# A change to a kernel

A Trainium2 kernel in raw Bass. Each change is traced through the code before it is run; then its result is given, and at the end why.

## The inputs

From the reference program:

~~~python
D_MODEL = 2048
BATCH = 1
SEQ = 256
DEPTH = 2
GRID_W = 64
CTX_LEN = 256
N_MIXERS = 2
MIXER_MLA = 0
MIXER_FOURIER = 1
N_MLA_LAYERS = (DEPTH + 1) // 2
N_FNO_LAYERS = DEPTH // 2
N_HEADS = 16
Q_LORA = 512
KV_LORA = 512
QK_NOPE = 128
QK_ROPE = 64
V_DIM = 128
ROPE_BASE = 10000.0
Q_BLOCK = 128
SM_SCALE = (QK_NOPE + QK_ROPE) ** -0.5
FNO_GROUPS = 8
FNO_GROUP_DIM = D_MODEL // FNO_GROUPS
D_FF = 5632
CONV_W = 3
NORM_EPS = 1e-6
N_MOD = 6
kernel_name = "hybrid_mla_fnet_convffn_dit"
_drawn_inputs = setup_inputs
def setup_inputs(seed: int = 0) -> dict:
    key = jax.random.key(seed)
    ks = jax.random.split(key, 20)
    nrm = jax.random.normal
    f32 = jnp.float32
    D = D_MODEL
    return {
        "x": nrm(ks[0], (BATCH, SEQ, D), f32),
        "c": nrm(ks[1], (BATCH, D), f32),
        "ctx": nrm(ks[2], (BATCH, CTX_LEN, D), f32),
        "c_ctx": nrm(ks[3], (D,), f32),
        "ada_w": nrm(ks[4], (DEPTH, D, N_MOD * D), f32) * D ** -0.5,
        "ada_b": nrm(ks[5], (DEPTH, N_MOD * D), f32) * 0.02,
        "norm1_g": 1.0 + 0.02 * nrm(ks[6], (DEPTH, D), f32),
        "norm2_g": 1.0 + 0.02 * nrm(ks[7], (DEPTH, D), f32),
        "mla_w_dqkv": nrm(ks[8], (N_MLA_LAYERS, D, Q_LORA + KV_LORA + QK_ROPE), f32) * D ** -0.5,
        "mla_q_norm_g": 1.0 + 0.02 * nrm(ks[9], (N_MLA_LAYERS, Q_LORA), f32),
        "mla_kv_norm_g": 1.0 + 0.02 * nrm(ks[10], (N_MLA_LAYERS, KV_LORA), f32),
        "mla_w_uq": nrm(ks[11], (N_MLA_LAYERS, Q_LORA, N_HEADS * (QK_NOPE + QK_ROPE)), f32) * Q_LORA ** -0.5,
        "mla_w_ukv": nrm(ks[12], (N_MLA_LAYERS, KV_LORA, N_HEADS * (QK_NOPE + V_DIM)), f32) * KV_LORA ** -0.5,
        "mla_w_o": nrm(ks[13], (N_MLA_LAYERS, N_HEADS * V_DIM, D), f32) * (N_HEADS * V_DIM) ** -0.5,
        "fno_w": nrm(ks[14], (N_FNO_LAYERS, D, D), f32) * D ** -0.5,
        "ffn_w_up": nrm(ks[15], (DEPTH, D, 2 * D_FF), f32) * D ** -0.5,
        "ffn_conv_w": nrm(ks[16], (DEPTH, CONV_W, 2 * D_FF), f32) * CONV_W ** -0.5,
        "ffn_conv_b": nrm(ks[17], (DEPTH, 2 * D_FF), f32) * 0.02,
        "ffn_w_down": nrm(ks[18], (DEPTH, D_FF, D), f32) * D_FF ** -0.5,
        "final_norm_g": 1.0 + 0.02 * nrm(ks[19], (D,), f32),
    }
def setup_inputs(seed=0):
    import zlib
    import numpy as np
    out = dict(_drawn_inputs(seed))
    spreads = {}
    factors = {'norm1_g': 6.941,
     'norm2_g': 2.841,
     'mla_q_norm_g': 8.0,
     'mla_kv_norm_g': 8.0,
     'ffn_conv_b': 3.589,
     'final_norm_g': 2.922}
    for name, (base, spread) in spreads.items():
        noise = np.random.default_rng([zlib.crc32(name.encode()), seed]).standard_normal(out[name].shape)
        drawn = base * np.exp(spread * noise) if base else spread * noise
        out[name] = __import__('jax').numpy.asarray(drawn.astype(out[name].dtype))
    for name, factor in factors.items():
        out[name] = (out[name] * factor).astype(out[name].dtype)
    return out
~~~

## The kernel

This version passes the check below. Parts that the changes do not touch are left out, as marked.

~~~python
from contextlib import ExitStack
import numpy as np
import concourse.bass as bass
from concourse import mybir
P = 128
D = 2048
KT = D // P
SEQ = 256
NTOK = 2 * SEQ
HEADS = 16
LORA = 512
LT = LORA // P
ROPE = 64
VD = 128
SM_SCALE = (128 + ROPE) ** -0.5
EPS = 1e-6
# ... lines 17 to 21 left out
RING = 4
# ... lines 23 to 30 left out
QUARTERS = 4
# ... lines 32 to 34 left out
C_KR = 4 * QUARTERS
C_HEAD = C_KR + 2
N_HEAD = 2 * HEADS
C_WO = C_HEAD + N_HEAD
# ... lines 39 to 50 left out
def backbone(nc, xT, ctxT, cond, ada_late, ada_b, gains, lat_gains, early_w, weights, conv, consts, rope,
# ... lines 52 to 55 left out
    with es:
        base = -(-nc.sbuf_base // 64) * 64
        room = nc.sbuf_usable_end - base
        es.enter_context(nc.sbuf_tensor("arena", [P, (room - 64) // 4], f32))
# ... lines 60 to 82 left out
        sq = place("sq", [P, NTOK])
# ... lines 84 to 163 left out
        bank = [es.enter_context(nc.psum_tensor(f"bank{i}", [P, 512], f32)) for i in range(8)]
        sem = lambda name: es.enter_context(nc.semaphore(name))
        raw_in = [sem(f"raw_in{s}") for s in range(RING)]
        ada_in = [sem(f"ada_in{s}") for s in range(ARING)]
        early_in = [sem(f"early_in{s}") for s in range(EARLY_RING)]
        x_in, ctx_in = [[sem(f"{n}_in{r}") for r in range(4)] for n in ("x", "ctx")]
        cond_in, const_in, small_in, conv_in, dft_in = (
            sem(n) for n in ("cond_in", "const_in", "small_in", "conv_in", "dft_in"))
        stored = sem("stored")
        hi_done, lo_done, chunk_used = sem("hi_done"), sem("lo_done"), sem("chunk_used")
        silu_c_done, silu_zero, silu_ready, ada_used, early_used = (
            sem("silu_c_done"), sem("silu_zero"), sem("silu_ready"), sem("ada_used"), sem("early_used"))
        rows_out, rows_turned = sem("rows_out"), sem("rows_turned")
        ada_rows, ada_turned = sem("ada_rows"), sem("ada_turned")
        acc_cleared, ada_summed, mod_done, scl_done = (
            sem("acc_cleared"), sem("ada_summed"), sem("mod_done"), sem("scl_done"))
        sq_done, sqt_done, norm_summed, var_done, std_done, rstd_done = (
            sem(n) for n in ("sq_done", "sqt_done", "norm_summed", "var_done", "std_done", "rstd_done"))
        sq0_done, lat_sq, lat_done, xr_done = sem("sq0_done"), sem("lat_sq"), sem("lat_done"), sem("xr_done")
        pre_done, h_hi_done, h_ready = sem("pre_done"), sem("h_hi_done"), sem("h_ready")
        lat_pre, lat_hi, lat_ready = sem("lat_pre"), sem("lat_hi"), sem("lat_ready")
# ... lines 185 to 192 stand in the diff
        s_done, negmax_done, exp_done, rinv_done, diag_done = (
            sem(n) for n in ("s_done", "negmax_done", "exp_done", "rinv_done", "diag_done"))
        t_done, pt_hi_done, pt_ready, o_done, o_hi_done, o_taken = (
            sem(n) for n in ("t_done", "pt_hi_done", "pt_ready", "o_done", "o_hi_done", "o_taken"))
        mid_done, left_done, silu_done, gated, a_hi_done, a_ready = (
            sem(n) for n in ("mid_done", "left_done", "silu_done", "gated", "a_hi_done", "a_ready"))
        dft_hi_done, dft_ready, ab_done, ab_hi_done, ab_ready, f_hi_done = (
            sem(n) for n in ("dft_hi_done", "dft_ready", "ab_done", "ab_hi_done", "ab_ready", "f_hi_done"))
        T_UP0, T_DFT = 4, 4 + 2 * FT
        T_UP1 = T_DFT + KT
        Y_WO, Y_FFN0 = 0, KT
        Y_FNO, Y_FFN1 = Y_FFN0 + 2 * KT, Y_FFN0 + 3 * KT
        NRM_KV, NRM_Q, NRM_L0F, NRM_L1, NRM_L1F, NRM_OUT = 2, 3, 4, 5, 6, 7
        H_L0F, H_L1, H_L1F, H_OUT = 32, 48, 64, 80
        SQ_ADDS = KT - 1
        FOURIER_AT = (5, 9, 13)
        PART_ADA = (0, 1, 4, 5)
        MOD_G2 = (MODS_EARLY + 4, MODS_EARLY + 8)
        def one(ap):
            return ap.rearrange("p o n -> p (o n)")
        def row(t, i):
# ... lines 214 to 220 left out
        def head_chunk(n):
            return C_HEAD + 3 + 2 * n
        def value_chunk(j):
            return head_chunk(2 * j - 2) + 1 if j else C_HEAD
        def rope_chunk(j):
            return head_chunk(2 * j - 1) if j else C_HEAD + 1
        def kq_chunk(m):
            return head_chunk(m - 1) + (m - 1) % 2 if m else C_HEAD + 2
# ... lines 229 to 231 left out
        def _(sp):
# ... lines 233 to 237 left out
            def follow_split(c, slot):
                if isinstance(c, int) and c + RING >= N_CHUNKS:
                    return
                sp.wait_ge(lo_done, c + 1)
# ... lines 242 to 271 left out
            follow_split(C_KR - RING, 0)
            follow_split(C_KR - RING + 1, 1)
# ... lines 274 to 276 left out
            for c in range(C_KR - RING + 2, C_HEAD + 7):
# ... lines 278 to 299 left out
            def ffn(c0, layer):
# ... lines 301 to 327 left out
                if layer == 0:
                    sp.wait_ge(chunk_used, c2)
# ... lines 330 to 347 left out
        def _(pool):
            def residual_squares(round_, after):
# ... lines 350 to 352 left out
                pool.tensor_copy(sq[:, 0:SEQ], sqt[:, 0, :]).then_inc(sq_done, 1)
                for m in range(1, KT - 1):
                    pool.wait_ge(sqt_done, t0 + m + 1)
                    pool.wait_ge(sq_done, a0 + m)
                    pool.tensor_tensor(sq[:, 0:SEQ], sq[:, 0:SEQ], sqt[:, m % 2, :], ALU.add).then_inc(sq_done, 1)
            residual_squares(0, (o_taken, 1 + HEADS))
            residual_squares(1, (norm_summed, NRM_L0F + 1))
            residual_squares(2, (norm_summed, NRM_L1 + 1))
            residual_squares(3, (norm_summed, NRM_L1F + 1))
        @block.scalar
        def _(act):
            def split(c, rounds):
                slot = rounds % RING
                act.wait_ge(raw_in[slot], 4 * (c - slot) + 16)
                if not (isinstance(c, int) and c < RING):
                    act.wait_ge(chunk_used, c - RING + 1)
                act.copy(w_hi[:, slot, :], raw[:, slot, :]).then_inc(hi_done, 1)
# ... lines 370 to 374 left out
            def std(k, cols):
                act.wait_ge(var_done, k)
                act.activation(rstd[:, 0:cols], rstd[:, 0:cols], ACT.Sqrt).then_inc(std_done, 1)
# ... lines 378 to 405 left out
                    split(4 * g + 1, 4 * g + 1)
                first_ready(g)
                for j in range(4):
                    first_hi(g, j)
                if g == QUARTERS - 1:
                    split(4 * g, 4 * g)
                    split(4 * g + 1, 4 * g + 1)
                split(4 * g + 2, 4 * g + 2)
                split(4 * g + 3, 4 * g + 3)
                for j in range(4, 2 * QK):
                    first_hi(g, j)
            def cq_square(t):
                act.wait_ge(chunk_used, C_KR - 2 + 2 * (t // 2))
                act.activation(cq_sq[:, t, :], cq_bank(t), ACT.Square).then_inc(lat_sq, 1)
            for t in range(LT):
                act.wait_ge(lat_done, t + 1)
                act.activation(acc0[:, t * NTOK:(t + 1) * NTOK], bank[t][:, :], ACT.Square).then_inc(lat_sq, 1)
            split(C_KR, C_KR)
            split(C_KR + 1, C_KR + 1)
            for t in range(LT):
                cq_square(t)
# ... lines 427 to 437 stand in the diff
                act.wait_ge(lat_pre, LT + m + 1)
                act.copy(cq_hi[:, m, :], cq[:, m, :]).then_inc(lat_hi, 1)
            def keys_turned():
                act.wait_ge(kr_step, 3)
                act.copy(kr_hi[0:ROPE, 0, :], kro[0:ROPE, :]).then_inc(kr_hi_done, 1)
                act.copy(kr_hi[ROPE:P, 1, :], kro[ROPE:P, :]).then_inc(kr_hi_done, 1)
            def v_high(j, e):
                act.wait_ge(*((chunk_used, value_chunk(j) + 1) if e else (v_done, j + 1)))
# ... lines 446 to 455 stand in the diff
                act.copy(qraw[:, :], bank[B_R][:, 0:SEQ]).then_inc(rq_taken, 1)
            def rope_high(j):
                act.wait_ge(rope_done, j + 1)
                act.copy(qr_hi[:, j % 2, :], tq[:, :]).then_inc(qr_hi_done, 1)
            def exps(n):
                for qt in range(2):
                    act.wait_ge(negmax_done, 2 * n + qt + 1)
                    act.activation(prob[:, qt, :], bank[4 + qt][:, :], ACT.Exp, bias=negmax[:, qt:qt + 1],
                                   accum_out=psum_row[:, qt:qt + 1]).then_inc(exp_done, 1)
            def diagonals(n):
                act.wait_ge(rinv_done, n + 1)
                for qt in range(2):
                    act.mul(diag[:, qt, :], ident, rinv[:, qt:qt + 1]).then_inc(diag_done, 1)
            def probs_high(n):
                for qt in range(2):
                    act.wait_ge(t_done, 2 * n + qt + 1)
                    act.copy(pt_hi[:, :, qt * P:(qt + 1) * P], bank[6 + qt][:, :].rearrange("p (t n) -> p t n", t=4))\
                        .then_inc(pt_hi_done, 1)
            def out_high(n):
                act.wait_ge(o_done, n + 1)
                act.copy(row(h_hi, n), bank[3][:, 0:SEQ]).then_inc(o_hi_done, 1)
            def head_split(c):
                if c <= C_WO + 3:
                    split(c, c)
            def ada_rows_out(b):
                act.wait_ge(ada_summed, b + 1)
                for n in range(ADA_BLOCKS[b][1]):
# ... lines 483 to 494 stand in the diff
            for n in range(HEADS):
                c, more, j = head_chunk(n), n + 1 < HEADS, n // 2 + 1
                diagonals(n)
                if n % 2 and more:
                    rope_take(j)
                if n:
                    out_high(n - 1)
                if n == HEADS // 2:
                    ada_rows_out(0)
                if n % 2:
                    head_split(c + 4)
                if more:
                    keys_high(n + 1)
                if n % 2 and more:
                    rope_high(j)
                if more:
                    queries_high(n + 1)
                if n % 2 == 0:
                    head_split(c + 4)
                probs_high(n)
# ... lines 515 to 522 left out
            def load_sqrt():
                act.activation(warm[:, :], ones[:, 0:1], ACT.Sqrt)
# ... lines 525 to 551 left out
            def ffn(c0, T0, P0, Y0, layer, after):
                def pair(c, T, Pn, f, j, s):
                    split(c + 4, c0)
                    split(c + 5, c0 + 1)
                    for g in range(2):
                        act.wait_ge(chunk_used, c + 2 * g + 2)
# ... lines 558 to 586 left out
                for c in range(c3 + 4, c3 + 28):
                    if c < N_CHUNKS:
                        split(c, c)
                    if 2 * (c - c3 - 4) >= 3 * (m + 1):
                        residual_square(Y0 + KT, 2 * layer + 1, (norm_summed, after), m)
                        m += 1
                for m in range(m, KT):
                    residual_square(Y0 + KT, 2 * layer + 1, (norm_summed, after), m)
# ... lines 595 to 616 left out
            square(C_FNO, Y_FNO, 2, (norm_summed, NRM_L1 + 1))
# ... lines 618 to 621 left out
        def _(dve):
            def split(c, slot):
                dve.wait_ge(hi_done, c + 1)
                dve.tensor_tensor(w_lo[:, slot, :], raw[:, slot, :], w_hi[:, slot, :].bitcast(f32), ALU.subtract)\
                    .then_inc(lo_done, 1)
# ... lines 627 to 634 left out
            def ada_step(b, k, e, a):
# ... lines 636 to 638 left out
                if isinstance(a, int) and a in (ADA_AT[B_DQKV], ADA_AT[B_HEADS]):
                    dve.tensor_scalar(acc[:, :], ada[:, slot, :], col, None, ALU.mult).then_inc(ada_used, 1)
                    return
                dve.wait_ge(ada_used, a - width + 1)
                dve.scalar_tensor_tensor(acc[:, :], ada[:, slot, :], col, acc[:, :], ALU.mult, ALU.add)\
                    .then_inc(ada_used, 1)
            def mods(b):
                first, n = ADA_BLOCKS[b]
                dve.wait_ge(ada_turned, b + 1)
                for i in range(n):
                    out, bias = [m[:, first + i, :].rearrange("p (q t) -> p t q", t=4) for m in (mod, bias_s)]
                    op = dve.tensor_tensor(out, bank[7][:, i * KT:(i + 1) * KT].rearrange("p (t q) -> p t q", t=4), bias,
                                           ALU.add)
                op.then_inc(mod_done, 1)
            def scales(i, scale, gain, need):
                dve.wait_ge(mod_done, need)
                dve.scalar_tensor_tensor(scl[:, i, :], scale, 1.0, gain_s[:, gain, :], ALU.add, ALU.mult)\
                    .then_inc(scl_done, 1)
            def invert(k, cols):
                dve.wait_ge(std_done, k)
# ... lines 659 to 668 left out
            def variance(cols, n):
                dve.tensor_scalar(rstd[:, 0:cols], bank[6][:, 0:cols], 1.0 / n, EPS, ALU.mult, ALU.add)\
                    .then_inc(var_done, 1)
            def first_mods(g):
# ... lines 673 to 675 left out
                dve.tensor_tensor(mod_c[:, :, ks], first[:, :, ks, 1], bias_s[:, 0:2, ks], ALU.add).then_inc(mod_done, 1)
                dve.tensor_tensor(mod[:, 0:2, ks], first[:, :, ks, 0], bias_s[:, 0:2, ks], ALU.add).then_inc(mod_done, 1)
                for i, md in ((1, mod_c), (0, mod)):
                    dve.wait_ge(mod_done, 2 * g + 2 - i)
                    dve.scalar_tensor_tensor(scl[:, i, ks], md[:, SC1, ks], 1.0, gain_s[:, 0, ks], ALU.add, ALU.mult)\
                        .then_inc(scl_done, 1)
                dve.wait_ge(scl_done, 2 * g + 2)
            def normalised(g, j):
                k, context = tile_of(g, j)
                dst, src, cols = (ctx_s, ctx_s, slice(0, SEQ)) if context else (h_pre, x, slice(SEQ, NTOK))
                dve.tensor_tensor(dst[:, k, :], src[:, k, :], rstd[:, cols], ALU.mult).then_inc(xr_done, 1)
            def first_lo(g, j):
                k, context = tile_of(g, j)
                dst, src, hi_part = (hc_lo, ctx_s, hc_hi) if context else (h_lo, h_pre, h_hi)
                dve.wait_ge(pre_done, 2 * QK * g + j + 1)
                lo_of(dst[:, k, :], src[:, k, :], hi_part[:, k, :], h_ready)
            def kr_take():
                dve.wait_ge(chunk_used, C_HEAD)
                dve.tensor_copy(kro[:, :], bank[7][:, :]).then_inc(kr_taken, 1)
            def kr_turn():
                dve.wait_ge(kr_rot, 1)
                dve.tensor_tensor(krt[:, :], bank[7][:, 0:SEQ], sin, ALU.mult).then_inc(kr_step, 1)
                dve.tensor_tensor(kro[:, SEQ:NTOK], kro[:, SEQ:NTOK], cos, ALU.mult).then_inc(kr_step, 1)
                dve.wait_ge(kr_step, 2)
                dve.tensor_tensor(kro[:, SEQ:NTOK], kro[:, SEQ:NTOK], krt[:, :], ALU.add).then_inc(kr_step, 1)
            def kr_low():
                dve.wait_ge(kr_hi_done, 1)
                lo_of(kr_lo[0:ROPE, 0, :], kro[0:ROPE, :], kr_hi[0:ROPE, 0, :], kr_ready)
                dve.wait_ge(kr_hi_done, 2)
# ... lines 705 to 710 stand in the diff
            dve.wait_ge(norm_summed, 2)
            variance(NTOK, D)
            invert(1, NTOK)
            for g in range(QUARTERS):
                for j in range(2 * QK):
                    normalised(g, j)
            dve.wait_ge(small_in, 16 * 4)
            for g in range(QUARTERS):
                first_mods(g)
                if g < QUARTERS - 1:
                    split(4 * g, 0)
                    split(4 * g + 1, 1)
                for j in range(4):
                    first_lo(g, j)
                if g == QUARTERS - 1:
                    split(4 * g, 0)
                    split(4 * g + 1, 1)
                split(4 * g + 2, 2)
                split(4 * g + 3, 3)
                for j in range(4, 2 * QK):
                    first_lo(g, j)
            split(C_KR, C_KR % RING)
            split(C_KR + 1, (C_KR + 1) % RING)
            dve.wait_ge(norm_summed, NRM_KV + 1)
            variance(NTOK, LORA)
            split(C_HEAD, C_HEAD % RING)
            kv_normalise()
            split(C_HEAD + 1, (C_HEAD + 1) % RING)
# ... lines 739 to 755 stand in the diff
            def v_low(j, e):
                dve.wait_ge(v_hi_done, 2 * j + e + 1)
                lo_of(v_lo[:, j % 2, 2 * e:2 * e + 2, :], bank[B_V[e]][:, :].rearrange("p (t n) -> p t n", t=2),
                      v_hi[:, j % 2, 2 * e:2 * e + 2, :], v_taken)
            def keys_low(m):
                dve.wait_ge(kn_hi_done, m + 1)
                lo_of(kn_lo[:, m % 2, :], bank[B_K][:, :], kn_hi[:, m % 2, :], kn_taken)
            def queries_low(m):
                dve.wait_ge(qn_hi_done, m + 1)
                dve.scalar_tensor_tensor(qn_lo[:, m % 2, :], bank[B_Q][:, 0:SEQ], SM_SCALE,
                                         qn_hi[:, m % 2, :].bitcast(f32), ALU.mult, ALU.subtract).then_inc(qn_taken, 1)
            def rope_cos(j):
                dve.wait_ge(rq_taken, j + 1)
                dve.scalar_tensor_tensor(tq[:, :], qraw[:, :], SM_SCALE, cos, ALU.mult, ALU.mult).then_inc(cos_done, 1)
            def rope_sin(j):
                dve.wait_ge(rot_done, j + 1)
                dve.wait_ge(cos_done, j + 1)
                dve.scalar_tensor_tensor(qraw[:, :], bank[B_R][:, 0:SEQ], SM_SCALE, sin, ALU.mult, ALU.mult)\
                    .then_inc(sin_done, 1)
                dve.wait_ge(sin_done, j + 1)
                dve.tensor_tensor(tq[:, :], tq[:, :], qraw[:, :], ALU.add).then_inc(rope_done, 1)
            def rope_low(j):
                dve.wait_ge(qr_hi_done, j + 1)
                lo_of(qr_lo[:, j % 2, :], tq[:, :], qr_hi[:, j % 2, :], qr_ready)
            def maximum(n, qt):
                dve.wait_ge(s_done, 2 * n + qt + 1)
                dve.reduce_max(negmax[:, qt:qt + 1], bank[4 + qt][:, :], axis=AX.X, negate=True).then_inc(negmax_done, 1)
            def inverse(n):
                dve.wait_ge(exp_done, 2 * n + 2)
                dve.reciprocal(rinv[:, :], psum_row[:, :]).then_inc(rinv_done, 1)
            def probs_low(n, qt):
                dve.wait_ge(pt_hi_done, 2 * n + qt + 1)
                lo_of(pt_lo[:, :, qt * P:(qt + 1) * P], bank[6 + qt][:, :].rearrange("p (t n) -> p t n", t=4),
                      pt_hi[:, :, qt * P:(qt + 1) * P], pt_ready)
            def out_low(n):
                dve.wait_ge(o_hi_done, n + 1)
                lo_of(row(h_lo, n), bank[3][:, 0:SEQ], row(h_hi, n), o_taken)
            def head_split(c):
                if c <= C_WO + 3:
                    split(c, c % RING)
# ... lines 796 to 810 stand in the diff
            maximum(0, 1)
            for n in range(HEADS):
                c, more, j, a = head_chunk(n), n + 1 < HEADS, n // 2 + 1, 4 * (n // 2)
                inverse(n)
                if n % 2 == 0:
                    if n == HEADS // 2:
                        dve.wait_ge(ada_summed, 1)
                    head_ada(a)
                    if n:
                        out_low(n - 1)
                    if more:
                        keys_low(n + 1)
                    if n == HEADS // 2:
                        mods(0)
                    if more:
                        queries_low(n + 1)
                    head_ada(a + 1)
                    probs_low(n, 0)
                    probs_low(n, 1)
                    head_split(c + 4)
                    if n + 2 < HEADS:
# ... lines 832 to 840 left out
                else:
                    head_ada(a + 3)
                    out_low(n - 1)
                    if more:
                        rope_cos(j)
                    head_split(c + 4)
                    if more:
                        keys_low(n + 1)
                        rope_sin(j)
                        queries_low(n + 1)
                        rope_low(j)
# ... lines 852 to 862 left out
            def residual(m, e, gate, *after):
# ... lines 864 to 866 left out
                dve.scalar_tensor_tensor(xm, bank[4 + e][:, 0:SEQ], g, xm, ALU.mult, ALU.add).then_inc(y_free, 1)
            def square(c0, b, gate):
                with dve.Fori(0, KT // 2) as i:
                    for t in range(2):
# ... lines 871 to 873 left out
                        residual(m, t, gate, chunk_used, c + 2)
                        split(c + 5, (c0 + 2 * t + 1) % RING)
            def norm(k, n_sum):
                dve.wait_ge(norm_summed, n_sum + 1)
                dve.tensor_scalar(rstd[:, 0:SEQ], bank[6][:, 0:SEQ], 1.0 / D, EPS, ALU.mult, ALU.add)\
                    .then_inc(var_done, 1)
                invert(k, SEQ)
            def normed(k, n_sum, h0, i, shift, results=None, between=None):
# ... lines 882 to 884 left out
                for m in range(KT + 2):
                    if m < KT:
                        dve.scalar_tensor_tensor(h_pre[:, m, :], x[:, m, :], scl[:, i, m:m + 1], rstd[:, 0:SEQ],
                                                 ALU.mult, ALU.mult).then_inc(pre_done, 1)
                    if m >= 2:
                        j = m - 2
                        dve.wait_ge(h_hi_done, h0 + j + 1)
                        dve.scalar_tensor_tensor(h_lo[:, j, :], h_pre[:, j, :], mod[:, shift, j:j + 1],
                                                 h_hi[:, j, :].bitcast(f32), ALU.add, ALU.subtract).then_inc(h_ready, 1)
                    if between:
                        between(m)
            def ffn(c0, T0, P0, layer):
                dve.wait_ge(conv_in, 16 * (layer + 1))
                def pair(c, Pn, f, j, s):
                    split(c + 4, c0 % RING)
                    split(c + 5, (c0 + 1) % RING)
                    for g in range(2):
# ... lines 902 to 904 left out
                        dve.scalar_tensor_tensor(v[:, 1:SEQ], b[:, 0:SEQ - 1], t[:, :, 0], v[:, 1:SEQ],
                                                 ALU.mult, ALU.add).then_inc(left_done, 1)
                        dve.wait_ge(left_done, 2 * Pn + g + 1)
                        dve.scalar_tensor_tensor(v[:, 0:SEQ - 1], b[:, 1:SEQ], t[:, :, 2], v[:, 0:SEQ - 1],
                                                 ALU.mult, ALU.add).then_inc(tile_taken, 1)
                        split(c + 6 + g, (c0 + 2 + g) % RING)
                    dve.wait_ge(silu_done, Pn + 1)
                    dve.tensor_tensor(ga[:, :], cv[:, s, 0, :], cv[:, s, 1, :], ALU.mult).then_inc(gated, 1)
# ... lines 913 to 937 left out
                def down(i, t, results=None):
# ... lines 939 to 947 left out
                    residual(m, t, gate, chunk_used, c1 + 4 * m + 4)
# ... lines 949 to 963 left out
                for t in range(8):
# ... lines 965 to 974 left out
                    for e in range(3):
                        if e:
                            residual(2 * t + e - 1, e - 1, gate,
                                     *((chunk_used, c3 + 3 * t + 3) if e == 2 else (y_done, 8 * layer + t + 1)))
# ... lines 979 to 1020 left out
            for m in range(KT):
                dve.scalar_tensor_tensor(h_pre[:, m, :], x[:, m, :], gain_s[:, 4, m:m + 1], rstd[:, 0:SEQ],
                                         ALU.mult, ALU.mult).then_inc(pre_done, 1)
        @block.tensor
        def _(pe):
# ... lines 1026 to 1035 left out
            def residual_sum(round_):
                pe.wait_ge(sq_done, SQ_ADDS * (round_ + 1))
                pe.matmul(bank[6][:, 0:SEQ], ones, sq[:, 0:SEQ], start=True, stop=False)
                pe.wait_ge(sqt_done, KT * (round_ + 1))
                pe.matmul(bank[6][:, 0:SEQ], ones, sqt[:, 1, :], start=False, stop=True)\
                    .then_inc(norm_summed, 1)
# ... lines 1042 to 1045 left out
            def lat_sum(squares, cols, need):
# ... lines 1047 to 1049 left out
                mm.then_inc(norm_summed, 1)
# ... lines 1051 to 1068 left out
            def turn(g):
                if g == 0:
                    pe.wait_ge(small_in, 16 * 4)
                    pe.wait_ge(var_done, 1)
# ... lines 1073 to 1078 left out
            def first_sums(n, r):
# ... lines 1080 to 1084 left out
                if r == 3:
                    mm.then_inc(norm_summed, 1)
# ... lines 1087 to 1108 left out
            def latent_unit(g, u):
                kk, half = u // 2, u % 2
                if u < 2:
                    pe.wait_ge(lo_done, 4 * g + 2 * u + 2)
                if half == 0:
                    pe.wait_ge(h_ready, 2 * (QK * g + kk + 1))
                for t in (2 * half, 2 * half + 1):
                    latent_kv(g, t, kk)
                for t in (2 * half, 2 * half + 1):
                    mm = latent_cq(g, t, kk)
                if kk == QK - 1:
                    mm.then_inc(chunk_used, 2)
            def latent_last():
                g = QUARTERS - 1
                for kk in range(QK):
                    pe.wait_ge(h_ready, 2 * (QK * g + kk + 1))
                    for t in range(LT):
                        if kk == 0 and t % 2 == 0:
                            pe.wait_ge(lo_done, 4 * g + 1 + t)
                        mm = latent_kv(g, t, kk)
                        if kk == QK - 1:
                            mm.then_inc(lat_done, 1)
                for t in range(LT):
                    if t % 2 == 0:
                        pe.wait_ge(lo_done, 4 * g + 2 + t)
                    for kk in range(QK):
# ... lines 1135 to 1145 stand in the diff
            pe.wait_ge(const_in, 16)
            pe.wait_ge(silu_ready, 1)
            for i in range(8):
                first_sums(i // 4, i % 4)
            for a in range(0, N_EARLY, 2):
                g, k = a // KT, a % KT
                early_pair(a)
                if g and k == 2:
                    turn(g - 1)
                if g and 6 <= k < 14:
                    units = {6: (0,), 8: (1, 2), 10: (3, 4), 12: (5,)}[k]
                    if g < QUARTERS - 1 and k == 12:
                        units = (5, 6, 7)
                    for u in units:
                        latent_unit(g - 1, u)
            turn(QUARTERS - 1)
            latent_unit(QUARTERS - 2, 6)
# ... lines 1163 to 1171 stand in the diff
                pe.wait_ge(lo_done, c + 1)
                if j:
                    pe.wait_ge(*((kn_taken, 2 * j) if e else (sin_done, j)))
                for t in range(2):
                    tok = slice((2 * e + t) * P, (2 * e + t + 1) * P)
                    for k in range(LT):
                        w = slice(2 * k * UNIT, 2 * (k + 1) * UNIT)
                        mm = moving(bank[B_V[e]][:, t * 2 * VD:(t + 1) * 2 * VD], ckv_hi[:, k, tok],
                                    ckv_lo[:, k, tok], w_hi[:, c % RING, w], w_lo[:, c % RING, w], k == 0, k == LT - 1)
                mm.then_inc(chunk_used if e else v_done, 1)
            def keys(m):
                c = kq_chunk(m)
                pe.wait_ge(lo_done, c + 1)
# ... lines 1185 to 1198 stand in the diff
                pe.wait_ge(v_taken, 2 * j + 1)
                for k in range(LT):
                    mm = product(bank[B_R][:, 0:SEQ], c % RING, k, cq_hi[:, k, :], cq_lo[:, k, :], k == 0, k == LT - 1)
                mm.then_inc(chunk_used, 1)
            def rotate(j):
                pe.wait_ge(rq_taken, j + 1)
                pe.matmul(bank[B_R][:, 0:SEQ], rot, qraw[:, :], start=True, stop=True).then_inc(rot_done, 1)
            def scores(m):
                buf, pair = m % 2, (m // 2) % 2
                pe.wait_ge(kn_taken, m + 1)
                pe.wait_ge(qn_taken, m + 1)
                if m % 2 == 0:
                    pe.wait_ge(qr_ready, m // 2 + 1)
                for qt in range(2):
                    rows = slice(qt * P, (qt + 1) * P)
                    out = bank[4 + qt][:, :]
                    q_hi, q_lo = qn_hi[:, buf, rows], qn_lo[:, buf, rows]
                    r_hi, r_lo = qr_hi[:, pair, rows], qr_lo[:, pair, rows]
                    pe.matmul(out, q_lo, kn_hi[:, buf, :], start=True, stop=False)
                    pe.matmul(out, q_hi, kn_lo[:, buf, :], start=False, stop=False)
                    pe.matmul(out, r_lo, kr_hi[:, buf, :], start=False, stop=False)
                    pe.matmul(out, r_hi, kr_lo[:, buf, :], start=False, stop=False)
                    pe.matmul(out, r_hi, kr_hi[:, buf, :], start=False, stop=False)
                    pe.matmul(out, q_hi, kn_hi[:, buf, :], start=False, stop=True).then_inc(s_done, 1)
            def transposes(n):
                for qt in range(2):
                    pe.wait_ge(diag_done, 2 * n + qt + 1)
                    for t in range(4):
                        mm = pe.matmul(bank[6 + qt][:, t * P:(t + 1) * P], prob[:, qt, t * P:(t + 1) * P],
                                       diag[:, qt, :], start=True, stop=True)
                    mm.then_inc(t_done, 1)
            def outputs(n):
                pe.wait_ge(pt_ready, 2 * n + 2)
                pe.wait_ge(o_taken, n + 1)
                pair, v = (n // 2) % 2, slice((n % 2) * VD, (n % 2 + 1) * VD)
                for t in range(4):
                    mm = moving(bank[3][:, 0:SEQ], v_hi[:, pair, t, v], v_lo[:, pair, t, v], pt_hi[:, t, :],
                                pt_lo[:, t, :], t == 0, t == 3)
                mm.then_inc(o_done, 1)
            pe.wait_ge(lat_ready, LT)
            values(0, 0)
            turn_keys()
# ... lines 1241 to 1249 stand in the diff
            for n in range(HEADS):
                j, more = n // 2 + 1, n + 1 < HEADS
                if n == HEADS // 2:
                    acc_rows(0)
                if n % 2 and more:
                    rope_queries(j)
                if more:
                    keys(n + 1)
                if n == HEADS // 2:
                    acc_turn(0)
                if n % 2 and more:
                    rotate(j)
                if more:
                    queries(n + 1)
                if n == HEADS // 2:
                    pe.wait_ge(mod_done, MODS_EARLY + 1)
                transposes(n)
                if n % 2 == 0 and n + 2 < HEADS:
                    values(j, 0)
                    values(j, 1)
# ... lines 1270 to 1273 left out
            def square(c0, Y0, hh, hl):
                with pe.Fori(0, KT // 2) as i:
                    for t in range(2):
                        pe.wait_ge(y_free, Y0 + 2 * i + t + 1)
                        for k in range(KT):
                            e = 2 * t + k // 8
                            if k % 8 == 0:
                                pe.wait_ge(lo_done, c0 + 4 * i + e + 1)
                            mm = product(bank[4 + t][:, 0:SEQ], (c0 + e) % RING, k % 8, hh[:, k, :], hl[:, k, :],
                                         k == 0, k == KT - 1)
                            if k % 8 == 7:
                                mm.then_inc(chunk_used, 1)
            def up(c0, T0, i, h0=None, turned=None):
                if h0 is not None:
                    pe.wait_ge(lo_done, c0 + 4)
                    for k in range(KT):
                        pe.wait_ge(h_ready, h0 + k + 1)
                        for g in range(2):
                            mm = product(bank[(T0 + g) % 4][:, 0:SEQ], (c0 + 2 * g + k // 8) % RING, k % 8,
                                         h_hi[:, k, :], h_lo[:, k, :], k == 0, k == KT - 1)
                            if k % 8 == 7 and g == 0:
                                mm.then_inc(chunk_used, 1)
                    mm.then_inc(chunk_used, 2)
                for g in range(0 if h0 is None else 2, 4):
                    pe.wait_ge(tile_taken, T0 + 4 * i + g - 3)
                    for k in range(KT):
                        e = 2 * g + k // 8
                        if k % 8 == 0:
                            pe.wait_ge(lo_done, c0 + 8 * i + e + 1)
                        mm = product(bank[(T0 + g) % 4][:, 0:SEQ], (c0 + e) % RING, k % 8, h_hi[:, k, :],
                                     h_lo[:, k, :], k == 0, k == KT - 1)
                        if k % 8 == 7:
                            mm.then_inc(chunk_used, 1)
                    if turned is not None and g == 0:
                        acc_turn(turned)
            def ffn(c0, T0, P0, Y0, h0, layer):
# ... lines 1310 to 1316 left out
                def down(i, t):
                    pe.wait_ge(y_free, Y0 + 2 * i + t + 1)
                    for k in range(PARTS[0]):
                        e = 4 * t + k // 8
                        if k % 8 == 0:
                            pe.wait_ge(lo_done, c1 + 8 * i + e + 1)
# ... lines 1323 to 1325 left out
                        if k % 8 == 7:
                            mm.then_inc(chunk_used, 1)
# ... lines 1328 to 1343 left out
                for t in range(KT):
                    pe.wait_ge(y_free, Y0 + KT + t + 1)
                    for k in range(PARTS[1]):
                        u = PARTS[1] * t + k
                        c = c3 + u // 8
                        if u % 8 == 0:
                            pe.wait_ge(lo_done, c + 1)
# ... lines 1351 to 1354 left out
                        if u % 8 == 7:
                            mm.then_inc(chunk_used, 1)
# ... lines 1357 to 1405 left out
def weight_stream(w_dqkv, w_uq, w_ukv, w_o, fno_w, w_up, w_down):
# ... lines 1407 to 1411 left out
    w_cq = tile_blocks(w_dqkv[:, :LORA])
    w_ckv = tile_blocks(w_dqkv[:, LORA:2 * LORA])
    w_kr = np.concatenate([w_dqkv[:, 2 * LORA:]] * 2, 1)
# ... lines 1415 to 1419 left out
    q = w_uq.reshape(LORA, HEADS, P + ROPE)
    kv = w_ukv.reshape(LORA, HEADS, P + VD)
# ... lines 1422 to 1426 left out
    def rope_q(p):
        w = np.zeros((8, P, P), np.float32)
        w[:LT] = tile_blocks(q[:, 2 * p:2 * p + 2, P:].reshape(LORA, P))[0]
# ... lines 1430 to 1455 left out
def constants():
    ident_ones = np.stack([np.eye(P), np.ones((P, P))], 1).astype(np.float32)
    half = ROPE // 2
    inv = np.power(np.float32(10000.0), -np.arange(0, half, 2, dtype=np.float32) / np.float32(half))
# ... lines 1460 to 1465 left out
    for b in range(0, P, half):
        for j in range(half // 2):
            turn[b + half // 2 + j, b + j] = -1.0
            turn[b + j, b + half // 2 + j] = 1.0
# ... lines 1470 to 1523 left out
~~~

## The check

Each version is built for the chip and then run in the instruction-level simulator with its race detector on. The run must end, and the outputs must be finite and agree with the reference within bounds. A version can fail by a data race, a semaphore race, a deadlock, NaN or inf, wrong values, a read of memory that it has not written, or a refusal by the build. The simulator fills memory that was never written with NaN and refuses most reads of bytes that still belong to an earlier tile. The race detector takes semaphore waits and drains, with what follows from them, as order. Queue order serves between TensorE's matmuls and transposes, except in the row-tile case below; on another engine it does not order a compute instruction's write after an earlier compute instruction's read, whatever the distance. It also counts as data races, when nothing orders them, two engines on one PSUM bank and 32-partition quadrant, reads included; two matmuls from different row tiles of one tiling mode into one bank and quadrant; and two Pool instructions in which different Q7 cores both read or both write the same 16 partitions, the cores being counted from each operand's start partition. A wait on an engine's compute instruction covers its earlier compute instructions. Most reads of SBUF or PSUM bytes last written under another tensor's name are refused, padding included.

## Change 1, to the kernel above

~~~diff
--- before.py
+++ after.py
@@ -185,8 +185,8 @@
         kr_taken, kr_rot, kr_step, kr_hi_done, kr_ready, kr_zero = (
             sem("kr_taken"), sem("kr_rot"), sem("kr_step"), sem("kr_hi_done"), sem("kr_ready"), sem("kr_zero"))
         tile_done, tile_taken, y_done, y_free = sem("tile_done"), sem("tile_taken"), sem("y_done"), sem("y_free")
-        v_done, v_hi_done, v_taken, kn_done, kn_hi_done, kn_taken, qn_hi_done, qn_taken = (
-            sem(n) for n in ("v_done", "v_hi_done", "v_taken", "kn_done", "kn_hi_done", "kn_taken", "qn_hi_done",
+        v_done, v_hi_done, v_taken, kn_done, kn_hi_done, kn_taken, q0_done, qn_hi_done, qn_taken = (
+            sem(n) for n in ("v_done", "v_hi_done", "v_taken", "kn_done", "kn_hi_done", "kn_taken", "q0_done", "qn_hi_done",
                              "qn_taken"))
         rq_taken, cos_done, rot_done, sin_done, rope_done, qr_hi_done, qr_ready = (
             sem(n) for n in ("rq_taken", "cos_done", "rot_done", "sin_done", "rope_done", "qr_hi_done", "qr_ready"))
@@ -427,11 +427,11 @@
             split(C_HEAD, C_HEAD)
             std(2, NTOK)
             split(C_HEAD + 1, C_HEAD + 1)
+            act.wait_ge(var_done, 3)
+            act.activation(sq[:, 0:SEQ], sq[:, 0:SEQ], ACT.Sqrt).then_inc(std_done, 1)
             for m in range(LT):
                 act.wait_ge(lat_pre, m + 1)
                 act.copy(ckv_hi[:, m, :], ckv[:, m, :]).then_inc(lat_hi, 1)
-            act.wait_ge(var_done, 3)
-            act.activation(sq[:, 0:SEQ], sq[:, 0:SEQ], ACT.Sqrt).then_inc(std_done, 1)
             split(C_HEAD + 2, C_HEAD + 2)
             split(C_HEAD + 3, C_HEAD + 3)
             for m in range(LT):
@@ -446,10 +446,10 @@
                 act.copy(v_hi[:, j % 2, 2 * e:2 * e + 2, :], bank[B_V[e]][:, :].rearrange("p (t n) -> p t n", t=2))\
                     .then_inc(v_hi_done, 1)
             def keys_high(m):
-                act.wait_ge(kn_done, m + 1)
+                act.wait_ge(*((kn_done, m) if m else (chunk_used, kq_chunk(0) + 1)))
                 act.copy(kn_hi[:, m % 2, :], bank[B_K][:, :]).then_inc(kn_hi_done, 1)
             def queries_high(m):
-                act.wait_ge(chunk_used, kq_chunk(m) + 1)
+                act.wait_ge(*((chunk_used, kq_chunk(m) + 1) if m else (q0_done, 1)))
                 act.mul(qn_hi[:, m % 2, :], bank[B_Q][:, 0:SEQ], SM_SCALE).then_inc(qn_hi_done, 1)
             def rope_take(j):
                 act.wait_ge(chunk_used, rope_chunk(j) + 1)
@@ -483,12 +483,12 @@
                     act.copy(ada_row[:, n, :], bank[7 - n][:, :]).then_inc(ada_rows, 1)
             v_high(0, 0)
             v_high(0, 1)
+            rope_take(0)
             keys_turned()
-            rope_take(0)
+            queries_high(0)
+            rope_high(0)
+            split(C_HEAD + 4, C_HEAD + 4)
             keys_high(0)
-            split(C_HEAD + 4, C_HEAD + 4)
-            rope_high(0)
-            queries_high(0)
             split(C_HEAD + 5, C_HEAD + 5)
             split(C_HEAD + 6, C_HEAD + 6)
             exps(0)
@@ -705,6 +705,9 @@
                 lo_of(kr_lo[ROPE:P, 1, :], kro[ROPE:P, :], kr_hi[ROPE:P, 1, :], kr_ready)
             def kv_normalise():
                 invert(2, NTOK)
+                dve.wait_ge(norm_summed, NRM_Q + 1)
+                dve.tensor_scalar(sq[:, 0:SEQ], bank[6][:, 0:SEQ], 1.0 / LORA, EPS, ALU.mult, ALU.add)\
+                    .then_inc(var_done, 1)
                 for m in range(LT):
                     dve.scalar_tensor_tensor(ckv[:, m, :], bank[m][:, :], lgain_s[:, 1, m:m + 1], rstd[:, :],
                                              ALU.mult, ALU.mult).then_inc(lat_pre, 1)
@@ -739,17 +742,13 @@
             for m in range(LT):
                 dve.wait_ge(lat_hi, m + 1)
                 lo_of(ckv_lo[:, m, :], ckv[:, m, :], ckv_hi[:, m, :], lat_ready)
-            dve.wait_ge(norm_summed, NRM_Q + 1)
-            dve.tensor_scalar(sq[:, 0:SEQ], bank[6][:, 0:SEQ], 1.0 / LORA, EPS, ALU.mult, ALU.add).then_inc(var_done, 1)
-            kr_take()
             dve.wait_ge(std_done, 3)
             dve.reciprocal(sq[:, 0:SEQ], sq[:, 0:SEQ]).then_inc(rstd_done, 1)
-            split(C_HEAD + 2, (C_HEAD + 2) % RING)
             dve.wait_ge(rstd_done, 3)
             for m in range(LT):
                 dve.scalar_tensor_tensor(cq[:, m, :], cq_bank(m), lgain_s[:, 0, m:m + 1], sq[:, 0:SEQ],
                                          ALU.mult, ALU.mult).then_inc(lat_pre, 1)
-            split(C_HEAD + 3, (C_HEAD + 3) % RING)
+            kr_take()
             for m in range(LT):
                 dve.wait_ge(lat_hi, LT + m + 1)
                 lo_of(cq_lo[:, m, :], cq[:, m, :], cq_hi[:, m, :], lat_ready)
@@ -796,15 +795,17 @@
             def head_ada(a):
                 ada_step(a // KT, a % KT, a % ARING, a)
             v_low(0, 0)
+            split(C_HEAD + 2, (C_HEAD + 2) % RING)
             kr_turn()
             v_low(0, 1)
+            rope_cos(0)
             kr_low()
-            rope_cos(0)
+            queries_low(0)
+            rope_sin(0)
+            rope_low(0)
+            split(C_HEAD + 3, (C_HEAD + 3) % RING)
             keys_low(0)
             split(C_HEAD + 4, (C_HEAD + 4) % RING)
-            rope_sin(0)
-            rope_low(0)
-            queries_low(0)
             split(C_HEAD + 5, (C_HEAD + 5) % RING)
             split(C_HEAD + 6, (C_HEAD + 6) % RING)
             maximum(0, 0)
@@ -1135,11 +1136,12 @@
                         mm = latent_cq(g, t, kk)
                     if t % 2:
                         mm.then_inc(chunk_used, 2)
-            def rope_keys(c, half):
+            def rope_keys(c, half, u0=0, u1=8):
                 pe.wait_ge(lo_done, c + 1)
-                for u in range(8):
+                for u in range(u0, u1):
                     mm = both_streams(bank[7][:, :], c % RING, u, 8 * half + u)
-                mm.then_inc(chunk_used, 1)
+                if u1 == 8:
+                    mm.then_inc(chunk_used, 1)
             def turn_keys():
                 pe.wait_ge(kr_taken, 1)
                 pe.matmul(bank[7][:, 0:SEQ], rot, kro[:, SEQ:NTOK], start=True, stop=True).then_inc(kr_rot, 1)
@@ -1163,9 +1165,10 @@
             latent_unit(QUARTERS - 2, 7)
             latent_last()
             lat_sum(acc0[:, :].rearrange("p (t n) -> p t n", t=LT), NTOK, LT)
-            rope_keys(C_KR, 0)
+            rope_keys(C_KR, 0, 0, 2)
             pe.wait_ge(var_done, 2)
             lat_sum(cq_sq, SEQ, 2 * LT)
+            rope_keys(C_KR, 0, 2, 8)
             rope_keys(C_KR + 1, 1)
             def values(j, e):
                 c = value_chunk(j)
@@ -1185,14 +1188,16 @@
                 pe.wait_ge(*((kn_taken, m) if m % 2 else (v_taken, m + 2)))
                 for k in range(LT):
                     mm = product(bank[B_K][:, :], c % RING, k, ckv_hi[:, k, :], ckv_lo[:, k, :], k == 0, k == LT - 1)
-                mm.then_inc(kn_done, 1)
+                mm.then_inc(kn_done if m else chunk_used, 1)
             def queries(m):
                 c = kq_chunk(m)
                 if m:
                     pe.wait_ge(qn_taken, m)
+                else:
+                    pe.wait_ge(lo_done, c + 1)
                 for k in range(LT):
                     mm = product(bank[B_Q][:, 0:SEQ], c % RING, 4 + k, cq_hi[:, k, :], cq_lo[:, k, :], k == 0, k == LT - 1)
-                mm.then_inc(chunk_used, 1)
+                mm.then_inc(chunk_used if m else q0_done, 1)
             def rope_queries(j):
                 c = rope_chunk(j)
                 pe.wait_ge(lo_done, c + 1)
@@ -1241,9 +1246,9 @@
             values(0, 1)
             pe.wait_ge(lat_ready, 2 * LT)
             rope_queries(0)
+            queries(0)
+            rotate(0)
             keys(0)
-            rotate(0)
-            queries(0)
             pe.wait_ge(kr_ready, 2)
             pe.wait_ge(kr_zero, 4)
             scores(0)
~~~

### Trace

1. The hunks, in order.
 - (a) New semaphore `q0_done`.
 - (b) ACT: the `sq` Sqrt moves ahead of the `ckv_hi` copies.
 - (c) `keys_high` and `queries_high` get new waits for m=0 and shifted `kn_done` counts.
 - (d) ACT head prologue is reordered.
 - (e) DVE: the `sq` variance moves into `kv_normalise`.
 - (f) DVE: `kr_take` goes after the `cq` writes, and the splits of C_HEAD+2 and C_HEAD+3 go into the head prologue.
 - (g) DVE head prologue is reordered.
 - (h) `rope_keys` can run part of its units, and chunk 16 is cut at u=2 around the cq `lat_sum`.
 - (i) PE: `keys(0)` signals `chunk_used`, `queries(0)` signals `q0_done`, later `keys` signal `kn_done`.
 - (j) PE order becomes queries, rotate, keys.

2. Constants. `C_KR`=16, `C_HEAD`=18, `head_chunk(0)`=21. `value_chunk(0)`=18 (slot 2), `rope_chunk(0)`=19 (slot 3), `kq_chunk(0)`=20 (slot 0), `kq_chunk(1)`=21 (slot 1). The two name lists in (a) have nine entries each and keep the same order.

3. Is `rope_keys` still one accumulation with one increment? `rope_keys(C_KR, 0, 0, 2)` runs u=0,1, and the second call runs u=2..7 and increments through `if u1 == 8`, giving `chunk_used` 17. `rope_keys(C_KR + 1, 1)` uses the defaults and gives 18. Between the parts `lat_sum` runs; DVE reads that sum from `bank[6]`, while the key group is in `bank[7]`. The Trainium skill says a `first_mm` matmul clears written bits only in its own 2 KiB bank, so the open group in bank 7 survives. The inside of `both_streams` is left out, but its unit index `8 * half + u` still runs 0 to 15 once.

4. Can `pe.wait_ge(var_done, 2)` stall after two units? DVE needs `norm_summed` 3, from the first `lat_sum`, already issued; then `variance` gives 2. The cq sum needs eight `lat_sq`. ACT gives four from `lat_done` and four from `cq_square`, waiting on `chunk_used` 14 and 16, reached in the latent part before `rope_keys`. Its splits of 16 and 17 wait on 13 and 14. The wait is met.

5. The square-root chain. DVE runs `invert(2, NTOK)` after `std_done` 2, waits `norm_summed` 4, and writes `sq` with `var_done` 3. ACT runs `std(2)`, split 19 (`chunk_used` 16), then `var_done` 3 and Sqrt, giving `std_done` 3. DVE waits that before the reciprocal, then `rstd_done` 3. Could ACT be stuck before `ckv_hi` while DVE needs it? `var_done` 3 now precedes the `lat_pre` writes and needs no `lat_hi`. Each semaphore is raised by one engine in order. The read of bank 6 follows PE's sum, and PE's next matmuls write bank 7.

6. Earlier use of `sq`: its new write still follows `norm_summed` 4, hence PE's earlier sums. ACT's in-place Sqrt follows `var_done`.

7. `cq` before `kr_take`. The removed predecessors are the `chunk_used` 18 wait and `hi_done` 21. The writes to `cq_bank` were completed by `latent_last` and the squares' reads of it are covered through `norm_summed` 4. Could `cq` share bytes with an operand that `rope_keys` still reads? The placement lines are left out; no printed line shows such an overlap. ACT's splits 20 and 21 still precede `cq_hi` and wait 17 and 18, and `kr_take` still precedes `cq_lo`. Its moved reading of bank 7 waits 18, and `turn_keys` waits `kr_taken`.

8. Moved splits. ACT writes `w_hi` for 20 and 21 as before. DVE's `split` waits `hi_done` 21 and 22, and ACT reached those only after `chunk_used` 17 and 18, so the old `w_lo` readers of slots 0 and 1 are finished. `lo_done` order remains 18, 19, 20, 21, 22. SP's refill of slot 0 with chunk 24 waits `lo_done` 21, later than before.
 ACT first needs chunk 24 in `split(C_HEAD + 6, ...)`, by which time DVE's split of 20 has had all it needs. Chunk 22 needs `lo_done` 19 and chunk 23 needs 20.

9. Prologue by hand.
 - PE: `values(0, 0)` uses `lo_done` 19 and gives `v_done` 1. `turn_keys` waits `kr_taken`, then `values(0, 1)` gives `chunk_used` 19. `rope_queries(0)` needs `lo_done` 20 and `v_taken` 1, giving 20.
 - DVE: `v_low(0, 0)`, then split 20 gives `lo_done` 21, then `kr_turn` after `kr_rot`, then `v_low(0, 1)`.
 - PE: `queries(0)` passes `lo_done` 21 and gives `q0_done`.
 - ACT: `rope_take(0)` at 20, `keys_turned` at `kr_step` 3, `queries_high(0)`.
 - DVE: `rope_cos`, `kr_low` after ACT's copies, `queries_low`, then `rope_sin` after `rot_done`. `rotate(0)` needs only `rq_taken`.
 - ACT: `rope_high` after `rope_done`, split 22 at `chunk_used` 19, then `keys_high(0)` at 21. PE `keys(0)` needs `lo_done` 21 and `v_taken` 2.
 - DVE: `rope_low`, split 21, `keys_low(0)`, split 22. No cycle appears.

10. Does `chunk_used` 21 still release all of slot 0? `keys(0)` is issued after `queries(0)` and signals 21; a wait on a PE instruction covers its earlier ones, so split 24 is safe. For m=1, `keys(1)` raises `kn_done` to 1, and `keys_high(1)` waits `(kn_done, m)` = 1; m=15 waits 15 of 15. `queries(1)` gives 22 = `kq_chunk(1)+1`.

11. PSUM in the prologue. `queries(0)` runs after `lat_ready` 8, so the `ckv` and `cq` sources in PSUM have been consumed. Could `B_Q` be the bank of `rotate` or `keys`? In the head loop `queries` waits only `qn_taken`, while DVE may still read the rope or key bank, so the passing loop requires a separate bank. ACT reads it after `q0_done`, DVE after `qn_hi_done`.

12. Scratch reuse. `rope_take` may now write `qraw` while `krt` or `kro` is live, and `rope_cos` writes `tq` before `kr_low`. Their addresses are left out and carry no printed overlap. `rope_sin` overwrites `qraw` after `rot_done` and `cos_done`, so PE's read and the earlier DVE read are ordered.

13. Weighing. No printed line gives a fault, a stall or a changed value. The riskiest new accesses are `queries(0)` reading slot 0, closed by `pe.wait_ge(lo_done, c + 1)`, and its release, closed by `keys(0)` signalling 21 after it. What remains is hidden buffer overlap for `cq`, `qraw` or `tq`. The forecast is a pass.

Verdict before the run: it passes the check (chance of passing: 85 in 100).

### Result

The version passed the check. It also gave the right result on a Trainium2 chip.

## Why change 1 passed

A near version failed with a data race:

~~~text
RaceCondition: Single-core race (core 0)
READ(w_lo_56) without proper synchronization with prior op WRITE(w_lo_56) which is DVE instruction #133, but this READ is only synchronized with DVE instructions through #132.
Prior Instruction I-3895 : DVE TensorTensor wait:S[hi_done]>=21 out=[dt.float32r@w_lo_56_set:[[4096, 128], [1, 1024]]] in=[dt.float32@raw_53_set:[[4096, 128], [1, 1024]], dt.float32@w_hi_55_set:[[4096, 128], [1, 1024]]] op=AluOpType.subtract  update:S[lo_done]++1
[cut]
~~~

From that version to this one:

~~~diff
--- before.py
+++ after.py
@@ -186,6 +186,6 @@
             sem("kr_taken"), sem("kr_rot"), sem("kr_step"), sem("kr_hi_done"), sem("kr_ready"), sem("kr_zero"))
         tile_done, tile_taken, y_done, y_free = sem("tile_done"), sem("tile_taken"), sem("y_done"), sem("y_free")
-        v_done, v_hi_done, v_taken, kn_done, kn_hi_done, kn_taken, qn_hi_done, qn_taken = (
-            sem(n) for n in ("v_done", "v_hi_done", "v_taken", "kn_done", "kn_hi_done", "kn_taken", "qn_hi_done",
+        v_done, v_hi_done, v_taken, kn_done, kn_hi_done, kn_taken, q0_done, qn_hi_done, qn_taken = (
+            sem(n) for n in ("v_done", "v_hi_done", "v_taken", "kn_done", "kn_hi_done", "kn_taken", "q0_done", "qn_hi_done",
                              "qn_taken"))
         rq_taken, cos_done, rot_done, sin_done, rope_done, qr_hi_done, qr_ready = (
@@ -447,8 +447,8 @@
                     .then_inc(v_hi_done, 1)
             def keys_high(m):
-                act.wait_ge(kn_done, m + 1)
+                act.wait_ge(*((kn_done, m) if m else (chunk_used, kq_chunk(0) + 1)))
                 act.copy(kn_hi[:, m % 2, :], bank[B_K][:, :]).then_inc(kn_hi_done, 1)
             def queries_high(m):
-                act.wait_ge(chunk_used, kq_chunk(m) + 1)
+                act.wait_ge(*((chunk_used, kq_chunk(m) + 1) if m else (q0_done, 1)))
                 act.mul(qn_hi[:, m % 2, :], bank[B_Q][:, 0:SEQ], SM_SCALE).then_inc(qn_hi_done, 1)
             def rope_take(j):
@@ -1189,12 +1189,14 @@
                 for k in range(LT):
                     mm = product(bank[B_K][:, :], c % RING, k, ckv_hi[:, k, :], ckv_lo[:, k, :], k == 0, k == LT - 1)
-                mm.then_inc(kn_done, 1)
+                mm.then_inc(kn_done if m else chunk_used, 1)
             def queries(m):
                 c = kq_chunk(m)
                 if m:
                     pe.wait_ge(qn_taken, m)
+                else:
+                    pe.wait_ge(lo_done, c + 1)
                 for k in range(LT):
                     mm = product(bank[B_Q][:, 0:SEQ], c % RING, 4 + k, cq_hi[:, k, :], cq_lo[:, k, :], k == 0, k == LT - 1)
-                mm.then_inc(chunk_used, 1)
+                mm.then_inc(chunk_used if m else q0_done, 1)
             def rope_queries(j):
                 c = rope_chunk(j)
~~~

The easiest place to break was the first head's pair of products. `queries(0)` now runs before `keys(0)`, and both read chunk 20 (`kq_chunk(0)`, slot 0) of `w_hi` and `w_lo`. Previously `keys(0)` came first and its `pe.wait_ge(lo_done, c + 1)` covered both; the printed `queries` had no such wait. The new branch `else: pe.wait_ge(lo_done, c + 1)` asks for `lo_done` 21, which DVE's split of C_HEAD+2 raises.

The near version lacks that branch. Its message names a DVE subtract waiting `hi_done` >= 21, which is the split of chunk 20, writing `w_lo`. A read of `w_lo` is ordered only through the DVE instruction before it. The reader's line is cut, but the printed code points to a matmul of `queries(0)`: the preceding `rope_queries(0)` waits `lo_done` only to 20, and its `v_taken` 1 is raised by DVE's `v_low(0, 0)`, just before that split; `keys(0)` has its own wait for `lo_done` 21.

The same hunks move the release. `keys(0)`, now last to read slot 0, raises `chunk_used` to 21, while `queries(0)` raises `q0_done`. ACT's split of chunk 24 waits `chunk_used` 21, so it cannot overwrite the slot under `keys(0)`. The deciding rule, that a read needs a semaphore wait reaching its writer on another engine, comes from the check and the message; the Trainium skill's overview likewise says engines synchronise only through semaphores.

The trace in hindsight. The forecast was right. Steps 9, 10 and 13 decided it: `queries(0)` passes `lo_done` 21, `keys(0)` gives `chunk_used` 21 after it, and step 13 names exactly the wait that the near version lacks. Recounted, these hold: split 20 gives `lo_done` 21, `keys(1)` raises `kn_done` to 1, `keys(15)` to 15, and `queries(1)` gives 22. Steps 7 and 12 rested on left-out buffer placement, step 3 partly on the left-out `both_streams`, and step 11 inferred the bank of `B_Q` from the head loop. The pass settles those doubts for the simulator, and the reported correct chip run agrees.

To carry over. When two consumers of one ring chunk swap order, check that the one now first has its own wait for the chunk's writer, and that the slot's release is signalled by the one now last.
